# A change to a kernel

A Trainium2 kernel in raw Bass. Each change is traced through the code before it is run; then its result is given, and at the end why.

## The inputs

From the reference program:

~~~python
D_MODEL = 1024
BATCH = 1
SEQ = 256
DEPTH = 2
GRID_W = 64
CTX_LEN = 256
EPS = 1e-6
N_MOD = 6
DN_QK_HEADS = 8
DN_V_HEADS = 16
DN_HEAD_DIM = 128
DN_REP = DN_V_HEADS // DN_QK_HEADS
DN_KEY_W = DN_QK_HEADS * DN_HEAD_DIM
DN_VAL_W = DN_V_HEADS * DN_HEAD_DIM
DN_CONV_W = 2 * DN_KEY_W + DN_VAL_W
DN_IN_W = DN_CONV_W + DN_VAL_W + 4 * DN_V_HEADS
DN_CONV = 5
DN_CHUNK = 64
ATT_Q_HEADS = 8
ATT_KV_HEADS = 2
ATT_GROUP = ATT_Q_HEADS // ATT_KV_HEADS
ATT_HEAD_DIM = 128
ATT_Q_W = ATT_Q_HEADS * ATT_HEAD_DIM
ATT_KV_W = ATT_KV_HEADS * ATT_HEAD_DIM
ATT_IN_W = ATT_Q_W + 2 * ATT_KV_W
ATT_BLOCK = 128
ROPE_THETA = 10000.0
PEER_HEADS = 8
PEER_N_KEYS = 128
PEER_N_EXPERTS = PEER_N_KEYS * PEER_N_KEYS
PEER_QUERY_DIM = 256
PEER_HALF = PEER_QUERY_DIM // 2
PEER_TOPK = 16
PEER_TOKEN_BLOCK = 128
N_DN_LAYERS = (DEPTH + 1) // 2
N_ATT_LAYERS = DEPTH // 2
N_EVEN = (DEPTH + 1) // 2
N_ODD = DEPTH // 2
A_GROUPS = 4
A_CHUNK = 128
A_WIDTH = D_MODEL // 2
B_HEADS = 8
D_FF = 2816
def setup_inputs(seed=0):
    out = dict(first_inputs(seed))
    for name, value in second_inputs(seed + 1).items():
        if name != "x":
            out[name + "_2"] = value
    return out
def setup_inputs(seed=0):
    import zlib
    import numpy as np
    out = dict(_drawn_inputs(seed))
    spreads = {}
    factors = {'norm1_g': 5.161,
     'norm2_g': 4.017,
     'dn_norm_g': 6.973,
     'att_qn_g': 8.0,
     'att_kn_g': 8.0,
     'ev_q_norm_2': 8.0,
     'ev_k_norm_2': 8.0,
     'ev_v_norm_2': 3.838,
     'od_a_re_2': 64.0,
     'od_a_im_2': 18.418,
     'od_log_dt_2': 20.508,
     'od_b_re_2': 31.416,
     'od_b_im_2': 30.04,
     'od_c_re_2': 31.424,
     'od_c_im_2': 31.088,
     'ffn_conv_b_2': 3.439}
    for name, (base, spread) in spreads.items():
        noise = np.random.default_rng([zlib.crc32(name.encode()), seed]).standard_normal(out[name].shape)
        drawn = base * np.exp(spread * noise) if base else spread * noise
        out[name] = jnp.asarray(drawn.astype(out[name].dtype))
    for name, factor in factors.items():
        out[name] = (out[name] * factor).astype(out[name].dtype)
    return out
~~~

## The kernel

This version passes the check below. Parts that the changes do not touch are left out, as marked.

~~~python
import itertools
from contextlib import ExitStack
import numpy as np
import concourse.bass as bass
import concourse.mybir as mybir
F32 = mybir.dt.float32
BF16 = mybir.dt.bfloat16
U32 = mybir.dt.uint32
ALU = mybir.AluOpType
ACT = mybir.ActivationFunctionType
AX = mybir.AxisListType.X
MUL, ADD, SUB = ALU.mult, ALU.add, ALU.subtract
# ... lines 13 to 36 left out
    off, at = {}, 0
# ... lines 38 to 46 left out
    def up(self, name=None):
        self.n += self.step
        if name is not None:
            self.values[name] = self.n
        return self.sem, self.step
    def now(self):
        return self.sem, self.n
    def at(self, name):
        return self.sem, self.values[name] if self.total else 1
# ... lines 56 to 64 left out
        self.bufs, self.landed = bufs, landed
# ... lines 66 to 81 left out
    def free(self, key, count):
        self.freed[key] = count.now()
# ... lines 84 to 88 left out
        psum = ctx.enter_context(nc.psum_tensor("psum", [128, 8, 512], F32))
        self.banks = [psum[:, b, :] for b in range(8)]
        self.X = self.tensor("x_res", 4 * 1024).rearrange("p (t d) -> p t d", t=4)
        self.ring = Ring([self.tensor(f"ring{n}", 2048) for n in range(3)], [self.lane(f"ring{n}_landed") for n in range(3)])
# ... lines 93 to 95 left out
        self.cv = self.tensor("consts", self.nconst)
# ... lines 97 to 132 left out
        self.P, self.V, self.S, self.G = (k.count(f"{n}_{name}") for n in ("pe", "dve", "act", "pool"))
        self.before = k.stages[-1] if k.stages else None
# ... lines 135 to 157 left out
    def turn(self, e, out, in_):
        n = in_.shape[0]
        return e.transpose(out, in_, self.k.const("ident")[0:n, 0:n])
def load_block(k, e, key, W, k0, nk, n0, nw):
    src = W[k0 * 128:(k0 + nk) * 128, n0:n0 + nw].rearrange("(k p) n -> p k n", p=128)
    k.ring.load(e, key, lambda a: a[:, 0:nk * nw].rearrange("p (k n) -> p k n", k=nk), src)
class TokenProj:
    def __init__(self, st, name, hT, KC, W, N, ntile, done, banks=None, base=0):
        self.st, self.name, self.hT, self.KC, self.W, self.N = st, name, hT, KC, W, N
        self.ntile, self.done, self.base = ntile, done, base
        self.banks = list(range(8)) if banks is None else banks
# ... lines 169 to 177 left out
        for (n0, nw), (k0, nk) in list(itertools.product(self.cols(), self.rows()))[a:b]:
            load_block(self.st.k, e, (self.st.name, self.name, n0, k0), self.W, k0, nk, self.base + n0, nw)
    def pe(self, e, first=0):
        ring, P, nb = self.st.k.ring, self.st.P, len(self.banks)
        for n0, nw in self.cols()[first:]:
# ... lines 183 to 201 left out
    def __init__(self, st, name, hT, KC, W, N, nt, done, banks, base=0):
        self.st, self.name, self.hT, self.KC, self.W, self.N = st, name, hT, KC, W, N
        self.nt, self.done, self.banks, self.base = nt, done, banks, base
# ... lines 205 to 209 left out
        for n0 in range(0, self.N, 256):
            load_block(self.st.k, e, (self.st.name, self.name, n0), self.W, 0, self.KC, self.base + n0, 256)
    def pe(self, e, between=None):
        ring, P, nb = self.st.k.ring, self.st.P, len(self.banks)
        for n0 in range(0, self.N, 256):
# ... lines 215 to 244 left out
        st, S = self.st, self.st.S
# ... lines 246 to 255 left out
        st, S = self.st, self.st.S
# ... lines 257 to 267 left out
        st, V = self.st, self.st.V
# ... lines 269 to 283 left out
        st, V = self.st, self.st.V
# ... lines 285 to 302 left out
        for _ in range(self.BUSY):
# ... lines 304 to 318 left out
    def __init__(self, st, name, pieces, banks=(0, 1, 2, 3)):
        self.st, self.name, self.banks = st, name, banks
        self.groups = []
        for src, dst, marks in pieces:
# ... lines 323 to 334 left out
        for g, (src, dst, m, marks) in enumerate(self.groups):
# ... lines 336 to 343 left out
        src, dst, m, marks = self.groups[g]
# ... lines 345 to 359 left out
        self.rows = k.al(128)
# ... lines 361 to 384 left out
        src = k.i["ada_w"][l][k0 * 128:(k0 + 4) * 128, n * 512:(n + 1) * 512].rearrange("(k p) n -> p k n", p=128)
# ... lines 386 to 399 left out
        k.gates = [k.lane(f"gates{l}_stored") for l in range(2)]
        k.al(128)
        self.ring = Ring([k.al(2048) for _ in range(8)], [k.lane(f"ada_ring{n}_landed") for n in range(8)])
        k.rings.append(self.ring)
        self.rows, self.bias, self.bcol = k.al(2048), k.al(128), k.al(16)
# ... lines 405 to 418 left out
        k, P, V = self.k, self.P, self.V
# ... lines 420 to 438 left out
        k, V = self.k, self.V
# ... lines 440 to 454 left out
class DeltaNet(Stage):
    def __init__(self, k):
# ... lines 457 to 459 left out
        self.qT, self.kT, self.kt = k.al2(4, 512), k.al2(4, 512), k.al3(4, 4, 128)
        self.vt = k.al3(4, 8, 128)
# ... lines 462 to 467 left out
        self.gates = k.al3(4, 2, 32)
# ... lines 469 to 479 left out
        self.rows = k.al2(2, 32)
# ... lines 481 to 489 left out
        self.bufs = {(hg, d): [k.al3(1, 4, 128)[:, 0] for _ in range(8)] for hg in range(2) for d in range(2)}
        self.pads = [k.al(520).rearrange("p (s t) -> p s t", s=2) for _ in range(2)]
        self.cvs = [k.al(512) for _ in range(2)]
# ... lines 493 to 499 stand in the diff
        self.blocks = {ch: b[0].rearrange("p h m -> p (h m)").rearrange("p (l h m) -> p l h m", l=4, h=4)
                       for ch, b in self.bufs.items()}
# ... lines 502 to 508 left out
# ... lines 509 to 515 stand in the diff
        self.l_crow = k.lane("mod_rows_landed")
        self.l_gc = k.lane("decay_sums_stored")
        self.l_rb = {ch: k.lane(f"decay_rows{ch[0]}{ch[1]}_landed") for ch in self.chains}
# ... lines 519 to 528 stand in the diff
        for half in range(2):
            jobs = self.jobs(half)
            for j in range(0, 16, 2):
                load_block(self.k, e, ("dn", "in", half, j), self.W, 0, 8, jobs[j][1] * 128, 256)
                if half == 0 and j == 0:
                    self.sp_late(e, 0, 0)
                elif j > 2:
# ... lines 536 to 552 stand in the diff
                for c in (self.P, self.V, self.S, self.G):
# ... lines 554 to 565 left out
    def sp_rows(self, e, half, i, ch):
        n, tok, h0 = self.place(half, ch, i)
        near, plain = self.decay_in(i, ch)
        flat = lambda a: a.rearrange("p h m -> p (h m)")
        lane = self.l_rb[ch]
        if i:
            e.wait_ge(*self.S.at((half, i - 1, ch, "x")))
        e.dma_start(flat(plain), self.gc_d[n, ch[1], h0:h0 + 4].rearrange("h t -> (h t)").partition_broadcast(128)).then_inc(*lane.up())
        for b, r in enumerate(self.quarters()):
            e.dma_start(flat(near)[r], self.gn_d[n, ch[1], b, h0:h0 + 4].rearrange("h t -> (h t)").partition_broadcast(32),
                        ).then_inc(*lane.up((half, i)))
# ... lines 577 to 592 left out
        k, G = self.k, self.G
# ... lines 594 to 615 left out
    def pool(self, e):
        k, i, G = self.k, self.k.i, self.G
# ... lines 618 to 626 left out
        e.dma_start(self.rows[:, 0, :], i["dn_a_log"][0].rearrange("a b -> (a b)").partition_broadcast(128)).then_inc(*self.l_alog.up())
        e.dma_start(self.rows[:, 1, :], i["dn_dt_bias"][0].rearrange("a b -> (a b)").partition_broadcast(128)).then_inc(*self.l_alog.up("l"))
# ... lines 629 to 635 stand in the diff
            for n, v in enumerate((1, 0)):
# ... lines 637 to 639 left out
    def pe(self, e):
        k, P, ring = self.k, self.P, self.k.ring
# ... lines 642 to 650 left out
        for k0 in (0, 4):
            e.wait_ge(*ring.ready(("dn", "gates", k0)))
            ws.append(ring.buf(("dn", "gates", k0))[:, 0:256].rearrange("p (k n) -> p k n", k=4) if ring.slot else None)
        for q in range(4):
            for a in range(2):
                m = e.matmul(k.banks[4][64 * a:64 * a + 64, :], ws[a][:, q, :], self.hT[:, 4 * a + q, :], start=q == 0, stop=q == 3,
                             tile_position=(0, 64 * a))
        m.then_inc(*P.up("gp"))
        for k0 in (0, 4):
            ring.free(("dn", "gates", k0), P)
# ... lines 661 to 680 stand in the diff
                if j:
                    self.pe_rows(e, half, j - 1)
                if j < len(self.LATE[half]):
                    self.pe_late(e, half, j)
                if half == 0 and j == 8:
                    self.pe_sums(e)
# ... lines 687 to 697 stand in the diff
            for c in (self.V, self.S, self.G):
# ... lines 699 to 701 left out
                e.wait_ge(*self.V.at(("zg", half, 3 - q, 512)))
# ... lines 703 to 710 stand in the diff
            e.wait_ge(*self.S.at(("oT", half)))
# ... lines 712 to 739 left out
    def pe_mod(self, e, half, j):
        b = self.k.banks[3]
        if j and j % 4 == 0 and j <= len(self.LATE[half]):
            e.wait_ge(*self.V.at(("arow", half, j - 1)))
            for q in range(4):
                m = e.matmul(b[32 * q:32 * q + 32, :], self.k.const("sel32"), self.arows[q], start=True, stop=True,
                             tile_position=(0, 32 * q))
            m.then_inc(*self.P.up(("fin", half, j // 4 - 1)))
        if half and j == 0:
            e.wait_ge(*self.l_crow.at("c0"))
            self.turn(e, b[:, 0:32], self.crow[0:32, :]).then_inc(*self.P.up("cols0"))
        if half and j == 13:
            e.wait_ge(*self.l_crow.at("c1"))
            e.wait_ge(*self.V.at(("fin", 1, 2)))
            self.turn(e, b[:, 0:64], self.crow[0:64, :]).then_inc(*self.P.up("cols1"))
    def pe_rows(self, e, half, j):
        if half == 0 and j == 1:
            e.wait_ge(*self.V.at("gate"))
# ... lines 758 to 775 stand in the diff
    def pe_sums(self, e):
        e.wait_ge(*self.V.at("g"))
        e.wait_ge(*self.S.at(("rows", 0, 6)))
        for n in range(4):
            for d in range(2):
                for w, name in enumerate((("le", "ge")[d], ("gt", "lt")[d], "ones", ("mid0", "mid1")[d])):
# ... lines 782 to 784 left out
    def act(self, e):
        k, S = self.k, self.S
# ... lines 787 to 791 left out
        e.activation(self.sp_, self.g, ACT.Abs, bias=0.0, scale=1.0).then_inc(*S.up())
        e.wait_ge(*S.now())
        e.activation(self.sp_, self.sp_, ACT.Exp, bias=0.0, scale=-1.0).then_inc(*S.up("sp1"))
        e.wait_ge(*self.V.at("sp2"))
        e.activation(self.sp_, self.sp_, ACT.Ln, bias=0.0, scale=1.0).then_inc(*S.up("sp3"))
        e.wait_ge(*self.V.at("g"))
        for n in range(4):
            e.activation(self.be[:, n], self.gates[:, n, :, 0:16], ACT.Sigmoid, bias=0.0, scale=1.0).then_inc(*S.up("be"))
# ... lines 800 to 807 stand in the diff
                    for m in range(2):
# ... lines 809 to 817 stand in the diff
                    for t in range(4):
                        for w, dst in enumerate((self.egc, self.erl, self.egl)):
                            e.activation(dst[:, t], bv[:, t, :, w, :], ACT.Exp, bias=0.0, scale=1.0).then_inc(*S.up("sums"))
                    for dst, sign in ((self.gcs, 1.0), (self.ngc, -1.0)):
                        for t in range(4):
                            e.activation(dst[:, t], bv[:, t, :, 3, :], ACT.Copy, bias=0.0, scale=sign).then_inc(*S.up("gcs"))
                e.wait_ge(*self.P.at(("cv", half, j)))
# ... lines 825 to 840 stand in the diff
            for n0 in (0, 512):
# ... lines 842 to 849 left out
            for t in range(4):
                e.wait_ge(*self.P.at(("oT", half, t, 4)))
                e.activation(self.oT[:, 4:8, t * 128:(t + 1) * 128], k.banks[t * 2 + 1].rearrange("p (h n) -> p h n", h=4),
                             ACT.Copy, bias=0.0, scale=k.vc[:, 88:89]).then_inc(*S.up(("oT", half)))
    def act_rows(self, e, half, j):
        S = self.S
        kind, c, n = self.jobs(half)[j]
        tb = self.k.banks[4 + j % 4]
        e.wait_ge(*self.P.at(("rw", half, j)))
        if kind != "v":
            ss = self.ssq if kind == "q" else self.ssk
            for t in range(4):
                if t:
                    e.wait_ge(*S.now())
                e.activation(self.sqs, tb[:, t * 128:(t + 1) * 128], ACT.Square, bias=0.0, scale=1.0,
                             accum_out=ss[:, t, n:n + 1]).then_inc(*S.up(("rows", half, j)))
        if kind != "q":
            dst = self.kt if kind == "k" else self.vt
            e.activation(dst[:, :, n, :], tb.rearrange("p (t d) -> p t d", t=4), ACT.Copy, bias=0.0,
                         scale=1.0).then_inc(*S.up(("rows", half, j)))
    def dve(self, e):
        k, V = self.k, self.V
# ... lines 872 to 883 left out
        for n in range(4):
            e.tensor_tensor(self.g[:, n], self.gates[:, n, :, 16:32], self.r4[1], ADD).then_inc(*V.up("dt"))
# ... lines 886 to 891 left out
            e.scalar_tensor_tensor(self.g[:, n], self.g[:, n], -1.0, self.r4[0], MUL, MUL).then_inc(*V.up("g"))
# ... lines 893 to 898 stand in the diff
                if half == 0 and j == 8:
# ... lines 900 to 909 left out
                e.wait_ge(*self.S.at(("evac", half, j)))
                if j >= 2:
                    e.wait_ge(*self.P.at(("rw", half, j - 2)))
                e.tensor_scalar(acc, p[:, :, 0:256], self.cw[:, c, 0:1], None, MUL).then_inc(*V.up())
# ... lines 914 to 923 stand in the diff
# ... lines 924 to 958 left out
    def place(self, half, ch, i):
        hg, d = ch
        n = ((0, 1, 2, 3) if d == 0 else (1, 0, 3, 2))[i]
        return n, slice(n * 128, (n + 1) * 128), half * 8 + hg * 4
    def near(self):
        out = []
        for other in range(2):
            for b in range(4):
                c = b ^ other
                out.append((slice(32 * b, 32 * b + 32), slice(32 * c, 32 * c + 32), slice(32 * other, 32 * other + 32)))
        for a in range(2):
            out.append((slice(64 * a, 64 * a + 64), slice(64 - 64 * a, 128 - 64 * a), slice(64, 128)))
        return out
# ... lines 972 to 982 left out
    def two(self, ch):
        b = 2 * (ch[0] * 2 + ch[1])
        return self.k.banks[b], self.k.banks[b + 1]
    PHASES, LAG = 24, 12
    def in_turns(self, program, e, half, behind=()):
        first, second = (program(e, half, self.chains[a:a + 2]) for a in (0, 2))
        behind = iter(behind)
        for n in range(4 * self.PHASES + self.LAG):
            if n < 4 * self.PHASES:
                next(first)
            if n >= self.LAG:
# ... lines 994 to 999 stand in the diff
        e.wait_ge(*self.V.at((half, 3, self.chains[1], "S")))
        for k0 in (0, 4):
            key = (self.name, z.name, 0, k0)
            e.wait_ge(*ring.ready(key))
            w = ring.buf(key).rearrange("p (k n) -> p k n", k=4)
            for t in range(4):
                for q in range(4):
                    m = e.matmul(z.bank(t, 0), self.hT[:, k0 + q, t * 128:(t + 1) * 128], w[:, q, :], start=k0 + q == 0,
                                 stop=k0 + q == 7)
                    if q == 1:
                        yield
                m.then_inc(*P.up((z.name, t, 0) if k0 else None))
                yield
            ring.free(key, P)
# ... lines 1014 to 1019 stand in the diff
            for ch in pair:
                n = self.place(half, ch, i)[0]
# ... lines 1022 to 1041 stand in the diff
                m.then_inc(*P.up(key("qk", ch)))
            yield
            for l in range(1, 5):
                for ch in pair:
                    Tc, Pc, Dc, Xc = self.small[ch]
                    X = wide(self.two(ch)[0][:, 256:384])
                    e.wait_ge(*G.at(key(f"lev{l}", ch)))
                    e.wait_ge(*V.at(key(f"P{l - 1}", ch)))
                    for h in range(4):
                        for r in self.quarters():
                            m = e.matmul(X[r, h, :], self.blocks[ch][r, l - 1, h, :], Pc[r, h, :], start=True, stop=True,
                                         tile_position=(r.start, r.start))
# ... lines 1054 to 1077 left out
            for h in range(4):
                for ch in pair:
                    D, Pc, X = self.bufs[ch][1], self.small[ch][1], wide(self.two(ch)[0][:, 256:384])
# ... lines 1081 to 1089 left out
            for h in range(4):
                for ch in pair:
                    Tc, Xc, Y = self.small[ch][0], self.small[ch][3], wide(self.two(ch)[0][:, 384:512])
                    for src, dst in self.corners(5, ch[1]):
                        m = e.matmul(Y[dst, h, :], Tc[dst, h, :], Xc[dst, h, :], start=True, stop=True,
                                     tile_position=(dst.start, dst.start))
# ... lines 1096 to 1101 left out
            for h in range(4):
                for ch in pair:
                    (src, dst), = self.corners(6, ch[1])
                    Pm, b0 = self.bufs[ch][4], self.two(ch)[0]
                    m = e.matmul(wide(b0[:, 256:512])[dst, h, :], Pm[dst, h, dst], self.k.const("ident")[dst, dst], start=True, stop=True,
                                 tile_position=(dst.start, dst.start))
# ... lines 1108 to 1112 left out
            for h in range(4):
                for ch in pair:
                    (src, dst), = self.corners(6, ch[1])
                    D, Pm, b0 = self.bufs[ch][1], self.bufs[ch][4], self.two(ch)[0]
                    m = e.matmul(wide(b0[:, 0:256])[dst, h, :], D[src, h, 64:128], Pm[src, h, src], start=True, stop=True,
                                 tile_position=(src.start, dst.start))
# ... lines 1119 to 1123 left out
            for h in range(4):
                for ch in pair:
                    (src, dst), = self.corners(6, ch[1])
                    T, X, b0 = *self.turned(ch), self.two(ch)[0]
                    m = e.matmul(wide(b0[:, 0:256])[dst, h, :], T[dst, h, :], X[dst, h, :], start=True, stop=True,
                                 tile_position=(dst.start, dst.start))
# ... lines 1130 to 1132 left out
            for ch in pair:
                Pm, M1 = self.bufs[ch][4], self.bv[ch] if first else self.bufs[ch][6]
                b1 = self.two(ch)[1]
# ... lines 1136 to 1141 stand in the diff
                for h in range(4):
# ... lines 1143 to 1145 left out
            for ch in pair if not first else ():
                b0, tok = self.two(ch)[0], self.place(half, ch, i)[1]
                Sv = self.bufs[ch][7].rearrange("p h n -> p (h n)")
# ... lines 1149 to 1153 left out
            for ch in pair:
                DT, T, b1 = self.bufs[ch][2], self.bufs[ch][3], self.two(ch)[1]
# ... lines 1156 to 1160 left out
            for ch in pair:
                D, T, b0 = self.bufs[ch][1], self.bufs[ch][3], self.two(ch)[0]
                e.wait_ge(*G.at(key("kr", ch)))
                e.wait_ge(*V.at(key("O", ch)))
                for h in range(4):
# ... lines 1166 to 1176 stand in the diff
        e.wait_ge(*self.l_rb[ch].at((half, i)))
        for h in range(4):
            a, c = h0 + h, ch[1]
            e.activation(near[:, h, :], near[:, h, :], ACT.Relu, bias=self.ngc[:, n, c, a:a + 1], scale=1.0).then_inc(*self.S.up())
            e.activation(plain[:, h, :], plain[:, h, :], ACT.Relu, bias=self.gcs[:, n, c, a:a + 1], scale=-1.0,
                         ).then_inc(*self.S.up((half, i, ch, "x")))
    def act_decay(self, e, half, i, ch, name):
        n = 1 if name == "DT" else 0
        if i:
            e.wait_ge(*self.P.at((half, i - 1, ch, "o" if n else "S")))
        e.wait_ge(*self.S.at((half, i, ch, "x")))
        e.activation(self.bufs[ch][1 + n], self.decay_in(i, ch)[n], ACT.Exp, bias=0.0, scale=-1.0).then_inc(*self.S.up((half, i, ch, name)))
    def act_chain(self, e, half, pair):
        P, V, S, G = self.P, self.V, self.S, self.G
        wide = lambda a: a.rearrange("p (h n) -> p h n", h=4)
        for i in range(4):
            first = i == 0
            key = lambda name, ch: (half, i, ch, name)
# ... lines 1195 to 1203 stand in the diff
            yield
            for l in range(1, 5):
                for ch in pair:
                    e.wait_ge(*P.at(key(f"X{l}", ch)))
                    e.activation(self.small[ch][3], wide(self.two(ch)[0][:, 256:384]), ACT.Copy, bias=0.0,
# ... lines 1209 to 1225 left out
            for ch in pair:
                (src, dst), = self.corners(6, ch[1])
                T, X = self.turned(ch)
# ... lines 1229 to 1243 left out
            for ch in pair:
                if i < 3:
                    self.act_near(e, half, i + 1, ch)
# ... lines 1247 to 1249 left out
    def pool_chain(self, e, half, pair):
# ... lines 1251 to 1266 stand in the diff
                for a, b in ((1, 2), (2, 5)):
# ... lines 1268 to 1273 left out
            for ch in pair:
                D, DT = self.bufs[ch][1], self.bufs[ch][2]
                e.tensor_tensor(D[:, :, 32:128], D[:, :, 32:128], beta(ch, 96), MUL).then_inc(*G.up(key("Db", ch)))
                e.wait_ge(*S.at(key("DT", ch)))
                e.tensor_tensor(DT, DT, rep(self.masks(ch[1])[0]), MUL).then_inc(*G.up(key("DTm", ch)))
                yield
            yield
# ... lines 1281 to 1286 stand in the diff
                e.wait_ge(*V.at(key("P4", ch)))
                if first:
# ... lines 1289 to 1300 left out
            for ch in pair:
                hg, d = ch
# ... lines 1303 to 1320 left out
    def pool_values(self, e, half, i, ch):
        n, tok, h0 = self.place(half, ch, i)
        e.tensor_tensor(self.bv[ch], self.vt[:, n, ch[0] * 4:ch[0] * 4 + 4, :],
                        self.be[:, n, ch[1], h0:h0 + 4].unsqueeze(2).to_broadcast([128, 4, 128]), MUL).then_inc(*self.G.up((half, i, ch, "bv")))
    def dve_mod(self, e, half, j):
        k, P, V, b = self.k, self.P, self.V, self.k.banks[3]
# ... lines 1327 to 1330 left out
            e.tensor_tensor(self.gb[m % 2], b, self.gb[m % 2], ADD).then_inc(*V.up(("fin", half, m)))
# ... lines 1332 to 1344 left out
    def dve_keys(self, e, half, j):
        V, S = self.V, self.S
# ... lines 1347 to 1350 left out
        elif j == 10:
            for n, ss in enumerate((self.ssq, self.ssk)):
# ... lines 1353 to 1355 left out
            e.tensor_scalar(self.ssq, self.ssq, float(128 ** (-0.5)), None, MUL).then_inc(*V.up())
# ... lines 1357 to 1365 stand in the diff
    def dve_chain(self, e, half, pair):
        P, V, S, G = self.P, self.V, self.S, self.G
        rep = lambda a: a.unsqueeze(1).to_broadcast([128, 4, 128])
        both = lambda a: a.rearrange("p (h n) -> p h n", h=2).unsqueeze(2).to_broadcast([128, 2, 2, 128])
        four = lambda a: a.rearrange("p (h r) n -> p h r n", h=2)
        v4 = lambda b: b.rearrange("p (h n) -> p h n", h=4)
        for i in range(4):
            first, fresh = i == 0, i in (0, 2)
            key = lambda name, ch: (half, i, ch, name)
            def col(a, ch):
                n, tok, h0 = self.place(half, ch, i)
                return a[:, n, ch[1], h0:h0 + 4].unsqueeze(2).to_broadcast([128, 4, 128])
# ... lines 1378 to 1386 stand in the diff
                e.wait_ge(*V.now())
# ... lines 1388 to 1396 left out
            for l in range(1, 5):
                yield
                for ch in pair:
                    Tc, Pc, Dc, Xc = self.small[ch]
                    e.wait_ge(*P.at(key(f"Y{l}", ch)))
                    e.tensor_tensor(Pc, Pc, v4(self.two(ch)[0][:, 384:512]), SUB).then_inc(*V.up(key(f"P{l}", ch)))
                    e.wait_ge(*V.now())
# ... lines 1404 to 1410 stand in the diff
                    DT = self.bufs[ch][2]
                    e.wait_ge(*P.at(key("qk", ch)))
                    e.wait_ge(*G.at(key("DTm", ch)))
                    e.tensor_tensor(four(DT), four(DT), both(self.two(ch)[1][:, 0:256]), MUL).then_inc(*V.up(key("DTq", ch)))
                yield
            yield
            if not first:
# ... lines 1418 to 1458 left out
                    e.tensor_copy(St, v4(b0)).then_inc(*V.up(key("S", ch)))
# ... lines 1460 to 1462 left out
                    e.tensor_tensor(St, St, v4(b0), ADD).then_inc(*V.up(key("S", ch)))
# ... lines 1464 to 1468 left out
    def act_first(self, e):
        st, S = self.st, self.st.S
        for n in self.pairs():
            if n:
                e.wait_ge(*S.at(("n_sq", 0)))
            e.activation(self.sq, st.k.X[:, self.tiles[n], :], ACT.Square, bias=0.0, scale=1.0,
                         accum_out=self.var[:, n:n + 1]).then_inc(*S.up(("n_sq", n)))
            e.wait_ge(*st.V.at(("n_mean", n)))
            v = self.var[:, n:n + 2]
            e.activation(v, v, ACT.Sqrt, bias=0.0, scale=1.0).then_inc(*S.up(("n_sd", n)))
        self.features(e, 0, range(4))
# ... lines 1480 to 1483 left out
        st, S = self.st, self.st.S
# ... lines 1485 to 1491 left out
        st, V = self.st, self.st.V
# ... lines 1493 to 1530 left out
        for half in range(2):
# ... lines 1532 to 1543 left out
        self.jobs = [(c, 0, 1 if c // 2 < self.alone else nt) for c in range(16)] + [(c, 1, nt) for c in range(2 * self.alone)]
# ... lines 1545 to 1605 left out
        k, P, V, S = self.k, self.P, self.V, self.S
        self.enter(e)
        key = (self.name, "sk")
# ... lines 1609 to 1639 left out
        for kind in "qs":
# ... lines 1641 to 1643 left out
        k, P, V, S = self.k, self.P, self.V, self.S
# ... lines 1645 to 1649 left out
        if kind in ("q", "qa", "qb"):
# ... lines 1651 to 1679 left out
        for half in range(2):
# ... lines 1681 to 1684 left out
        k, P, V, S = self.k, self.P, self.V, self.S
# ... lines 1686 to 1703 left out
        k, P, V, S = self.k, self.P, self.V, self.S
# ... lines 1705 to 1743 left out
        for kind in "qs":
# ... lines 1745 to 1747 left out
        k, P, S = self.k, self.P, self.S
# ... lines 1749 to 1763 left out
        for half in range(2):
# ... lines 1765 to 1770 left out
        e.activation(b, b, ACT.Exp, bias=0.0, scale=1.0, accum_out=self.sm[u % 4]).then_inc(*self.S.up(("exp", u)))
# ... lines 1772 to 1791 left out
        k, P, V, S = self.k, self.P, self.V, self.S
# ... lines 1793 to 1797 left out
        for _ in self.dve_choose(e, 0):
# ... lines 1799 to 1801 left out
        for _ in self.dve_choose(e, 1):
# ... lines 1803 to 1824 left out
        for _ in range(n):
# ... lines 1826 to 1828 left out
        V, g = self.V, 16 * u + s
# ... lines 1830 to 1837 left out
        V, S, c = self.V, self.S, slice(2 * q, 2 * q + 2)
# ... lines 1839 to 1848 left out
        k, V = self.k, self.V
# ... lines 1850 to 1859 left out
        V, wrk = self.V, self.wrk[:, 0:n]
# ... lines 1861 to 1873 left out
        P, V, S = self.P, self.V, self.S
# ... lines 1875 to 1925 left out
    e.activation(st, st, ACT.Sqrt, bias=0.0, scale=1.0).then_inc(*S.up((name, "sd")))
# ... lines 1927 to 1929 left out
        self.st, self.place, self.width, self.values, self.scale, self.put = st, place, width, values, scale, put
# ... lines 1931 to 1933 left out
        st, P, V, S = self.st, self.st.P, self.st.V, self.st.S
# ... lines 1935 to 1958 left out
        st, P, V, S = self.st, self.st.P, self.st.V, self.st.S
# ... lines 1960 to 1976 left out
        st, P, V, S = self.st, self.st.P, self.st.V, self.st.S
# ... lines 1978 to 1996 left out
    PE = {18: {6: 1, 8: 1, 10: 1, 12: 1}, **{u: {1: 1, 4: 1, 7: 1, 10: 1, 13: 1} for u in range(20, 24)}, 24: {1: 1, 4: 1, 7: 1, 10: 1},
          25: {4: 2, 9: 2, 13: 1, 14: 1}, 26: {6: 1, 8: 1, 10: 1, 12: 1}, 27: {15: 1}, **RUN}
# ... lines 1999 to 3107 left out
class S5(Stage):
    def __init__(self, k):
# ... lines 3110 to 3118 left out
        T = k.tables
# ... lines 3120 to 3198 left out
    def pool(self, e):
        T, V, P, G = self.k.tables, self.V, self.P, self.G
# ... lines 3201 to 3207 left out
    def two(self, a):
        return a.unsqueeze(1).to_broadcast([128, 2, 256])
# ... lines 3210 to 3331 left out
~~~

## The check

Each version is built for the chip and then run in the instruction-level simulator with its race detector on. The run must end, and the outputs must be finite and agree with the reference within bounds. A version can fail by a data race, a semaphore race, a deadlock, NaN or inf, wrong values, a read of memory that it has not written, or a refusal by the build. The simulator fills memory that was never written with NaN and refuses most reads of bytes that still belong to an earlier tile.

## Change 1, to the kernel above

~~~diff
--- before.py
+++ after.py
@@ -493,7 +493,9 @@
         self.sqs = k.al(128)
         self.rb = [[k.arena[:, work + 16384 + 1024 * d + 512 * n:work + 16896 + 1024 * d + 512 * n].rearrange("p (h m) -> p h m", h=4)
                     for n in range(2)] for d in range(2)]
-        self.chains = list(self.bufs)
+        self.chains = [(1, 0), (1, 1), (0, 0), (0, 1)]
+        self.kk = {(hg, n): self.bufs[hg, n][6].rearrange("p h m -> p (h m)")[:, 0:256] if n < 2 else
+                   self.vt[:, n - 2, hg * 4:hg * 4 + 2, :].rearrange("p h m -> p (h m)") for hg in range(2) for n in range(4)}
         self.bv = {ch: k.al3(1, 4, 128)[:, 0] for ch in self.chains}
         self.small = {ch: [b[n].rearrange("p h m -> p (h m)")[:, a:a + 128].rearrange("p (h m) -> p h m", h=4)
                            for n, a in ((3, 0), (3, 128), (3, 256), (5, 0))] for ch, b in self.bufs.items()}
@@ -509,7 +511,7 @@
         k.top = work + 16384
         self.gs = [k.al(1024) for _ in range(2)]
         self.z = [TokenProj(self, f"z{h}", self.hT, 8, self.W, 1024, 4,
-                            lambda t, n0, h=h: self.S.at(("z", h, t, n0)), base=4096 + h * 1024) for h in range(2)]
+                            lambda t, n0, h=h: self.S.at(("z", h, t, n0)), banks=[4, 5, 6, 7, 0, 1, 2, 3], base=4096 + h * 1024) for h in range(2)]
         self.l_lev, self.l_cw, self.l_alog = k.lane("lev_landed"), k.lane("dnconv_landed"), k.lane("alog_landed")
         self.l_gs = k.lane("dn_gate_rows_landed")
         self.l_gb = [k.lane(f"late_ada_bias{n}_landed") for n in range(2)]
@@ -519,10 +521,13 @@
     LATE = [[(0, 4), (0, 5), (0, 6), (0, 7), (0, 8), (0, 9), (0, 10), (0, 11)],
             [(1, 0), (1, 1), (1, 2), (1, 3), (1, 6), (1, 7), (1, 8), (1, 9), (1, 4), (1, 5), (1, 10), (1, 11)]]
     def job_bank(self, j):
-        return self.k.banks[j % 3 if j < 12 else j % 4]
+        return self.k.banks[j % 3 if j < 12 else j % 2]
+    def row_bank(self, j):
+        return self.k.banks[4 + j % 4 if j < 10 else 4 if j == 10 else 2 if j < 15 else 7]
+    EARLY = 13
     def jobs(self, half):
         return [("q", half * 4 + n, n) for n in range(4)] + [("k", 8 + half * 4 + n, n) for n in range(4)] + \
-               [("v", 16 + half * 8 + n, n) for n in range(8)]
+               [("v", 16 + half * 8 + n, n) for n in (4, 5, 6, 7, 0, 1, 2, 3)]
     def sp(self, e):
         for k0 in (0, 4):
             load_block(self.k, e, ("dn", "gates", k0), self.W, k0, 4, 6144, 64)
@@ -536,17 +541,20 @@
                     self.sp_late(e, half, j - 2)
             if half == 0:
                 self.sp_sums(e)
-            e.wait_ge(*self.V.at(("fin", half, len(self.LATE[half]) // 4 - 1)))
-            for ch in self.chains:
+            e.wait_ge(*self.P.at(("arow", half, len(self.LATE[half]) - 1)))
+            for ch in self.chains[0:2]:
+                self.sp_rows(e, half, 0, ch)
+            e.wait_ge(*self.V.at("cols1" if half else ("fin", 0, 1)))
+            for ch in self.chains[2:4]:
                 self.sp_rows(e, half, 0, ch)
             self.z[half].sp(e, 0, 3)
             e.wait_ge(*self.P.at(("rw", half, 15)))
             for i in range(1, 4):
                 for ch in self.chains:
                     hg, d = ch
-                    if hg or i > 1:
-                        e.wait_ge(*self.S.at((half, i - 1 + hg, (1 - hg, d), "DT")))
-                        e.wait_ge(*self.S.at((half, i - 1 + hg, (1 - hg, d), "D")))
+                    if not hg or i > 1:
+                        e.wait_ge(*self.S.at((half, i - hg, (1 - hg, d), "DT")))
+                        e.wait_ge(*self.S.at((half, i - hg, (1 - hg, d), "D")))
                     self.sp_rows(e, half, i, ch)
             self.z[half].sp(e, 3)
             if half == 0:
@@ -629,7 +637,8 @@
         for half in range(2):
             self.pool_late(e, half)
             e.wait_ge(*self.S.at("sums"))
-            self.in_turns(self.pool_chain, e, half)
+            for _ in self.in_turns(self.pool_chain, e, half):
+                pass
             self.meet(e, G, ("chain", half))
             e.wait_ge(*k.gates[0].at("all"))
             e.wait_ge(*self.V.at(("unit", half)))
@@ -661,20 +670,23 @@
         for half in range(2):
             if half:
                 self.meet(e, P, "half")
+            z = self.pe_z_first(e, half)
+            turns = self.in_turns(self.pe_chain, e, half, z)
             for j, (kind, c, n) in enumerate(self.jobs(half)):
                 key = ("dn", "in", half, j // 2 * 2)
                 if j % 2 == 0:
                     e.wait_ge(*ring.ready(key))
-                if j == 15:
-                    e.wait_ge(*self.V.at("cols1" if half else ("fin", 0, 1)))
-                elif j >= 3:
-                    e.wait_ge(*self.S.at(("evac", half, j - 3)))
+                if j >= 3:
+                    e.wait_ge(*self.S.at(("evac", half, j - 2 if j >= 14 else j - 3)))
                 w = ring.buf(key).rearrange("p (k n) -> p k n", k=8)
                 for q in range(8):
                     m = e.matmul(self.job_bank(j), w[:, q, j % 2 * 128:(j % 2 + 1) * 128], self.hT[:, q, :], start=q == 0, stop=q == 7)
-                m.then_inc(*P.up(("cv", half, j)))
-                if j % 2:
-                    ring.free(key, P)
+                    if q == 7:
+                        m.then_inc(*P.up(("cv", half, j)))
+                        if j % 2:
+                            ring.free(key, P)
+                    if j >= self.EARLY and q % 2:
+                        next(turns)
                 if half == 0 and j == 0:
                     self.pe_gates(e)
                 self.pe_mod(e, half, j)
@@ -687,11 +699,14 @@
                 if half == 0 and j == 9:
                     e.wait_ge(*self.S.at("gcs"))
                     self.turn(e, k.banks[6][:, 0:128], self.gcs.rearrange("p n d h -> p (n d h)")).then_inc(*P.up("gcr"))
-                if j >= 11 and j < 15:
-                    self.pe_keys(e, half, j - 11)
+                if j in (11, 12):
+                    for n in (2, 3) if j == 11 else (0, 1):
+                        self.pe_keys(e, half, n)
+            for _ in range(3):
+                next(turns)
             self.pe_rows(e, half, 15)
-            z = self.pe_z_first(e, half)
-            self.in_turns(self.pe_chain, e, half, z)
+            for _ in turns:
+                pass
             P.mark(("chain", half))
             for _ in z:
                 pass
@@ -703,8 +718,8 @@
             for t in range(4):
                 for h0 in (0, 4):
                     b = t * 2 + h0 // 4
-                    if b >= 4:
-                        e.wait_ge(*self.S.at(("z", half, b - 4, 512)))
+                    if b < 4:
+                        e.wait_ge(*self.S.at(("z", half, b, 512)))
                     for h in range(4):
                         m = self.turn(e, k.banks[b][:, h * 128:(h + 1) * 128], self.O[:, t, h0 + h, :])
                     m.then_inc(*P.up(("oT", half, t, h0)))
@@ -758,18 +773,22 @@
         e.wait_ge(*self.S.at(("silu", half, j)))
         if half == 0 and j == 10:
             e.wait_ge(*self.V.at("gcr"))
-        if j >= 12:
-            e.wait_ge(*(self.S if j % 2 else self.V).at(("kTe", half, j - 12)))
+        if j == 15:
+            e.wait_ge(*self.V.at((half, 0, self.chains[1], "DTq")))
+        elif j >= 12:
+            e.wait_ge(*self.S.at(("rows", half, j - 1)))
+        elif j == 11:
+            e.wait_ge(*self.S.at(("evac", half, 11)))
         elif j >= 4:
-            e.wait_ge(*self.S.at(("rows", half, j - 4)))
+            e.wait_ge(*self.S.at(("rows", half, j - 2 if j == 10 else j - 4)))
         kind, c, n = self.jobs(half)[j]
         src = self.qT[:, n, :] if kind == "q" else self.cvs[j % 2]
         for t in range(4):
-            m = self.turn(e, self.k.banks[4 + j % 4][:, t * 128:(t + 1) * 128], src[:, t * 128:(t + 1) * 128])
+            m = self.turn(e, self.row_bank(j)[:, t * 128:(t + 1) * 128], src[:, t * 128:(t + 1) * 128])
         m.then_inc(*self.P.up(("rw", half, j)))
     def pe_keys(self, e, half, n):
         e.wait_ge(*self.V.at(("kts", half)))
-        e.wait_ge(*self.S.at(("rows", half, 8 + n)))
+        e.wait_ge(*self.S.at(("rows", half, (10, 9, 6, 7)[n])))
         for t in range(4):
             m = self.turn(e, self.k.banks[4 + n][:, t * 128:(t + 1) * 128], self.kt[:, t, n, :])
         m.then_inc(*self.P.up(("kT", half, n)))
@@ -800,8 +819,8 @@
         for half in range(2):
             if half:
                 self.meet(e, S, "half")
-            jobs = self.jobs(half)
-            for j, (kind, c, n) in enumerate(jobs):
+            turns = self.in_turns(self.act_chain, e, half)
+            for j, (kind, c, n) in enumerate(self.jobs(half)):
                 if j:
                     self.act_rows(e, half, j - 1)
                 if j == 10:
@@ -809,9 +828,10 @@
                         e.wait_ge(*self.V.at(("ssr", half, m)))
                         ss = (self.ssq, self.ssk)[m]
                         e.activation(ss, ss, ACT.Sqrt, bias=0.0, scale=1.0).then_inc(*S.up(("ssd", half, m)))
-                if j in (13, 15):
-                    e.wait_ge(*self.P.at(("kT", half, j - 12)))
-                    e.activation(self.kT[:, j - 12, :], k.banks[j - 8], ACT.Copy, bias=0.0, scale=1.0).then_inc(*S.up(("kTe", half, j - 12)))
+                if j in (11, 12):
+                    h = 3 if j == 11 else 1
+                    e.wait_ge(*self.P.at(("kT", half, h)))
+                    e.activation(self.kT[:, h, :], k.banks[4 + h], ACT.Copy, bias=0.0, scale=1.0).then_inc(*S.up(("kTe", half, h)))
                 if half == 0 and j == 8:
                     e.wait_ge(*self.P.at("sums"))
                     bv = k.banks[6].rearrange("p (n d w h) -> p n d w h", n=4, d=2, w=4)
@@ -825,16 +845,28 @@
                 e.wait_ge(*(self.V.at(("conv", half, j - 2)) if j >= 2 else self.V.at(("pads", half))))
                 e.activation(self.pads[j % 2][:, :, 2:258], self.job_bank(j).rearrange("p (s t) -> p s t", s=2), ACT.Copy,
                              bias=0.0, scale=1.0).then_inc(*S.up(("evac", half, j)))
+                early = j - self.EARLY + 1
+                if early in (0, 1, 2):
+                    next(turns)
+                    next(turns)
+                elif early == 3:
+                    next(turns)
                 e.wait_ge(*self.V.at(("conv", half, j)))
                 dst = self.qT[:, n, :] if kind == "q" else self.cvs[j % 2]
                 e.activation(dst, self.cvs[j % 2], ACT.Silu, bias=0.0, scale=1.0).then_inc(*S.up(("silu", half, j)))
-            e.wait_ge(*k.gates[half].at("all"))
+                if early == -1:
+                    self.act_first(e, half, self.chains[0:2])
+                elif early == 2:
+                    e.wait_ge(*k.gates[half].at("all"))
+                    self.act_first(e, half, self.chains[2:4])
+                if early in (0, 1, 2):
+                    next(turns)
+                    next(turns)
+            for _ in range(3):
+                next(turns)
             self.act_rows(e, half, 15)
-            for ch in self.chains:
-                self.act_near(e, half, 0, ch)
-                for name in ("D", "DT"):
-                    self.act_decay(e, half, 0, ch, name)
-            self.in_turns(self.act_chain, e, half)
+            for _ in turns:
+                pass
             self.meet(e, S, ("chain", half))
             e.wait_ge(*self.V.at(("om", half)))
             e.activation(self.st, self.st, ACT.Sqrt, bias=0.0, scale=1.0).then_inc(*S.up(("osd", half)))
@@ -893,6 +925,7 @@
         for half in range(2):
             if half:
                 self.meet(e, V, "half")
+            turns = self.in_turns(self.dve_chain, e, half)
             for p in self.pads:
                 e.memset(p, 0.0).then_inc(*V.up(("pads", half)))
             for j, (kind, c, n) in enumerate(self.jobs(half)):
@@ -914,10 +947,16 @@
                 for w in range(1, 5):
                     e.wait_ge(*V.now())
                     e.scalar_tensor_tensor(acc, p[:, :, w:w + 256], self.cw[:, c, w:w + 1], acc, MUL, ADD).then_inc(*V.up(("conv", half, j)))
+                    if j >= self.EARLY - 1 and w in (1, 3):
+                        next(turns)
                 if j < len(self.LATE[half]):
                     e.wait_ge(*self.P.at(("arow", half, j)))
                     e.tensor_copy(self.arows[j % 4], k.banks[3]).then_inc(*V.up(("arow", half, j)))
-            self.in_turns(self.dve_chain, e, half)
+                if self.EARLY - 1 <= j < 15:
+                    next(turns)
+                    next(turns)
+            for _ in turns:
+                pass
             self.meet(e, V, ("chain", half))
             e.wait_ge(*V.now())
             O = self.O
@@ -994,6 +1033,7 @@
                 next(second)
             if n > 4 * self.PHASES:
                 next(behind, None)
+            yield
     def pe_z_first(self, e, half):
         ring, P, z = self.k.ring, self.P, self.z[half]
         e.wait_ge(*self.V.at((half, 3, self.chains[0], "S")))
@@ -1014,6 +1054,7 @@
     def pe_chain(self, e, half, pair):
         P, V, S, G = self.P, self.V, self.S, self.G
         wide = lambda a: a.rearrange("p (h n) -> p h n", h=4)
+        late = pair[0] != self.chains[0]
         for i in range(4):
             first = i == 0
             key = lambda name, ch: (half, i, ch, name)
@@ -1022,20 +1063,25 @@
                 bv = self.two(ch)[0][:, 0:256].rearrange("p (q n) -> p q n", q=2)
                 if not first:
                     e.wait_ge(*V.at((half, i - 1, ch, "S")))
-                if first:
-                    e.wait_ge(*S.at(("rows", half, 15)))
-                    e.wait_ge(*S.at(("kTe", half, 3)))
-                    e.wait_ge(*V.at(("kTe", half, 2)))
-                for rows, cols, at in self.near():
-                    for q in range(2):
-                        kq = self.kT[:, ch[0] * 2 + q, n * 128:(n + 1) * 128]
-                        m = e.matmul(bv[rows, q, at], kq[:, rows], kq[:, cols], start=True, stop=True, tile_position=(0, rows.start))
-                m.then_inc(*P.up(key("kk", ch)))
+                elif late:
+                    e.wait_ge(*S.at(("rows", half, 14) if ch[1] else ("evac", half, 14)))
+                else:
+                    e.wait_ge(*S.at(("kTe", half, 1)))
+                    e.wait_ge(*V.at(("kTe", half, 0)))
+                if i % 2 == 0:
+                    for rows, cols, at in self.near():
+                        for q in range(2):
+                            kq = self.kT[:, ch[0] * 2 + q, n * 128:(n + 1) * 128]
+                            m = e.matmul(bv[rows, q, at], kq[:, rows], kq[:, cols], start=True, stop=True, tile_position=(0, rows.start))
+                    m.then_inc(*P.up(key("kk", ch)))
                 yield
             for ch in pair:
                 b1, tok = self.two(ch)[1], self.place(half, ch, i)[1]
                 if not first:
                     e.wait_ge(*V.at((half, i - 1, ch, "O")))
+                elif late:
+                    e.wait_ge(*S.at(("evac", half, 15)))
+                    e.wait_ge(*V.at("cols1" if half else ("fin", 0, 1)))
                 for q in range(2):
                     m = e.matmul(b1[:, q * 128:(q + 1) * 128], self.kT[:, ch[0] * 2 + q, tok], self.qT[:, ch[0] * 2 + q, tok],
                                  start=True, stop=True)
@@ -1136,6 +1182,7 @@
                 if first:
                     e.wait_ge(*G.at(key("bv", ch)))
                     e.wait_ge(*V.at(key("DTq", ch)))
+                    e.wait_ge(*S.at(("rows", half, 15)))
                 else:
                     e.wait_ge(*V.at(key("vb", ch)))
                 e.wait_ge(*S.at(key("P6", ch)))
@@ -1166,11 +1213,18 @@
                     m = e.matmul(b0[:, h * 128:(h + 1) * 128], D[:, h, :], T[:, h, :], start=True, stop=True)
                 m.then_inc(*P.up(key("S", ch)))
                 yield
-    def keys(self, ch):
-        return self.bufs[ch][6].rearrange("p h n -> p (h n)")[:, 0:256].rearrange("p (q n) -> p q n", q=2)
+    def keys(self, half, i, ch):
+        return self.kk[ch[0], self.place(half, ch, i)[0]].rearrange("p (q n) -> p q n", q=2)
+    def keys_mark(self, half, i, ch):
+        return self.S.at((half, i - 1, (ch[0], 1 - ch[1]), "kk") if i % 2 else (half, i, ch, "kk"))
     def turned(self, ch):
         return [self.bufs[ch][n].rearrange("p h n -> p (h n)")[:, a:a + 256].rearrange("p (h n) -> p h n", h=4)
                 for n, a in ((3, 0), (5, 128))]
+    def act_first(self, e, half, pair):
+        for ch in pair:
+            self.act_near(e, half, 0, ch)
+            for name in ("D", "DT"):
+                self.act_decay(e, half, 0, ch, name)
     def act_near(self, e, half, i, ch):
         n, tok, h0 = self.place(half, ch, i)
         near, plain = self.decay_in(i, ch)
@@ -1195,9 +1249,13 @@
             for ch in pair:
                 if not first:
                     self.act_decay(e, half, i, ch, "D")
-                e.wait_ge(*P.at(key("kk", ch)))
-                e.activation(self.keys(ch), self.two(ch)[0][:, 0:256].rearrange("p (q n) -> p q n", q=2), ACT.Copy, bias=0.0,
-                             scale=1.0).then_inc(*S.up(key("kk", ch)))
+                if i % 2 == 0:
+                    e.wait_ge(*P.at(key("kk", ch)))
+                    if i:
+                        e.wait_ge(*G.at((half, 1, (ch[0], 0), "bv")))
+                        e.wait_ge(*G.at((half, 1, (ch[0], 1), "bv")))
+                    e.activation(self.keys(half, i, ch), self.two(ch)[0][:, 0:256].rearrange("p (q n) -> p q n", q=2), ACT.Copy, bias=0.0,
+                                 scale=1.0).then_inc(*S.up(key("kk", ch)))
                 yield
             for ch in pair if not first else ():
                 self.act_decay(e, half, i, ch, "DT")
@@ -1251,16 +1309,15 @@
         P, V, S, G = self.P, self.V, self.S, self.G
         rep = lambda a: a.unsqueeze(1).to_broadcast([128, 4, 128])
         four = lambda a: a.rearrange("p (h r) n -> p h r n", h=2)
+        late = pair[0] != self.chains[0]
         for i in range(4):
             first = i == 0
             key = lambda name, ch: (half, i, ch, name)
             beta = lambda ch, w: self.be[:, self.place(half, ch, i)[0], ch[1], half * 8 + ch[0] * 4:half * 8 + ch[0] * 4 + 4].unsqueeze(
                 2).to_broadcast([128, 4, w])
             for ch in pair if first else ():
-                e.wait_ge(*V.at(("fin", half, len(self.LATE[half]) // 4 - 1)))
-                e.wait_ge(*S.at(("rows", half, 15)))
+                e.wait_ge(*S.at(key("x", ch)))
                 e.memset(self.bufs[ch][4], 0.0).then_inc(*G.up(key("zero", ch)))
-                self.pool_values(e, half, 0, ch)
             for ch in pair:
                 Dc, lev = self.small[ch][2], self.lev[:, ch[1]]
                 e.wait_ge(*V.at(key("Dc", ch)))
@@ -1281,6 +1338,9 @@
             yield
             yield
             yield
+            for ch in pair if first else ():
+                e.wait_ge(*S.at(("rows", half, 15 if late else 11)))
+                self.pool_values(e, half, 0, ch)
             yield
             for ch in pair:
                 Pm, Pc = self.bufs[ch][4], self.small[ch][1]
@@ -1357,9 +1417,10 @@
             for m in range(4):
                 e.tensor_tensor(self.kt[:, m], self.kt[:, m], self.ssk[:, m, :].unsqueeze(2).to_broadcast([128, 4, 128]), MUL,
                                 ).then_inc(*V.up(("kts", half)))
-        if j in (12, 14):
-            e.wait_ge(*self.P.at(("kT", half, j - 12)))
-            e.tensor_copy(self.kT[:, j - 12, :], self.k.banks[j - 8]).then_inc(*V.up(("kTe", half, j - 12)))
+        if j in (11, 12):
+            h = 2 if j == 11 else 0
+            e.wait_ge(*self.P.at(("kT", half, h)))
+            e.tensor_copy(self.kT[:, h, :], self.k.banks[4 + h]).then_inc(*V.up(("kTe", half, h)))
     def dve_turn(self, e, src, dst):
         a, b = (x.rearrange("p h n -> p (h n)") for x in (src, dst))
         return e.transpose(b, a)
@@ -1378,9 +1439,10 @@
             sm = lambda a: a.unsqueeze(2).to_broadcast([128, 2, 2, a.shape[2]])
             for ch in pair:
                 Tc, Pc, Dc, Xc = self.small[ch]
-                D, kk = self.bufs[ch][1], self.keys(ch)
+                D, kk = self.bufs[ch][1], self.keys(half, i, ch)
                 n, tok, h0 = self.place(half, ch, i)
-                e.wait_ge(*S.at(key("kk", ch)))
+                e.wait_ge(*self.keys_mark(half, i, ch))
+                e.wait_ge(*S.at(key("D", ch)))
                 if not first:
                     e.wait_ge(*P.at((half, i - 1, ch, "S")))
                 e.tensor_tensor(four(Dc), four(D[:, :, 0:32]), sm(kk[:, :, 0:32]), MUL).then_inc(*V.up())
@@ -1404,7 +1466,7 @@
                     self.dve_turn(e, Pc, Tc).then_inc(*V.up(key(f"T{l}", ch)))
                 ch = pair[(l + 1) % 2]
                 if l < 3:
-                    D, kk = self.bufs[ch][1], self.keys(ch)
+                    D, kk = self.bufs[ch][1], self.keys(half, i, ch)
                     e.wait_ge(*G.at(key("Db", ch)))
                     e.tensor_tensor(four(D[:, :, 32:128]), four(D[:, :, 32:128]), sm(kk[:, :, 32:128]), MUL).then_inc(*V.up(key("Dk", ch)))
                 else:
~~~

### Trace

1. Hunks in order.
- Setup: `self.chains` becomes (1,0),(1,1),(0,0),(0,1). New `self.kk` holds key products in `bufs[..][6]` for n<2 and in `vt` slots for n=2,3.
- z projection: banks reordered to 4,5,6,7,0,1,2,3.
- `job_bank`: j>=12 uses j % 2. New `row_bank`: 4+j%4 below 10, bank 4 at 10, bank 2 for 11..14, bank 7 at 15. `EARLY` is 13, and the v jobs run 4..7 then 0..3.
- `sp`: row loads start by pairs, and the ring waits swap hg.
- `pool`, `pe`, `act`, `dve`: `in_turns` becomes a generator, in `pe`, `act` and `dve` advanced inside the job loop.
- `pe` oT: waits are on z for b<4.
- `pe_rows`: new waits, writes `row_bank(j)`. `pe_keys`: waits on rows (10,9,6,7)[n], writes banks 4+n, now called at j=11 (n=2,3) and j=12 (n=0,1).
- `act`: kTe at 11 and 12, first decays early. `act_first` and `keys_mark` are new.
- `pe_chain`, `act_chain`, `pool_chain`, `dve_chain`: kk is computed on even i only; late pair waits are added.
- `dve_keys`: kTe at 11 and 12.

2. Job banks. Does any projection overwrite an unevacuated bank? j=11 uses bank 2 (last j=8) and waits evac 8. j=12 uses bank 0 (last j=9), waits evac 9. j=13 uses bank 1 (last j=10), waits evac 10. j=14 uses bank 0 (last j=12), and `j - 2 if j >= 14` gives evac 12. j=15 uses bank 1 (last 13), waits evac 13. All match. ACT evacuates through the same `self.job_bank(j)`.

3. Row banks, writer side. Row 8 goes to bank 4, row 9 to bank 5, row 10 to bank 4 again with a wait on rows 8. Row 11 goes to bank 2 after evac 11. Rows 12, 13, 14 go to bank 2 after rows j-1. Row 15 goes to bank 7 after `DTq` of chain (1,1), whose b1 is bank 7, so the qk product there has been consumed. The writer's waits fit `row_bank`, provided "rows j" really means that `row_bank(j)` was read.

4. Row banks, reader side. The reader is `act_rows`, printed in full and touched by no hunk (the act hunk ends at its call site and the next hunk is in `dve`). It has `tb = self.k.banks[4 + j % 4]`. By hand:
- j=9: writer 5, reader 5. Agrees.
- j=10: writer bank 4, reader 4+2 = bank 6.
- j=11: writer bank 2, reader bank 7.
- j=12: writer 2, reader 4. j=13: writer 2, reader 5. j=14: writer 2, reader 6.
- j=15: writer 7, reader 7. Agrees.
So for jobs 10 to 14 ScalarE reads a bank that its `rw` wait does not cover. These are v jobs, so the copy fills `vt[:, :, n, :]` with something other than the transposed values. That alone gives wrong values; the ordering on those banks must be followed too.

5. First mismatch in time, half 0, j=10. On TensorE at iteration 11: projection 11, then `pe_rows(e, 0, 10)` waits silu 10, V "gcr" and rows 8, writes bank 4, and increments ("rw", 0, 10). `LATE[0]` has 8 entries, so no `pe_late`. Next is `pe_keys(e, 0, 2)`: it waits V ("kts", 0) and S ("rows", 0, 6), then transposes into `self.k.banks[4 + n]` = bank 6. On ScalarE at iteration 11: `act_rows(e, 0, 10)` waits ("rw", 0, 10), then reads all 512 columns of bank 6 into `vt`.

6. Is there an order between the ACT read of bank 6 and the PE write of bank 6? ACT's wait is satisfied by rw 10, which precedes the kT 2 transposes, so the read is not held until after them. PE's waits before kT 2 name rows 6 and kts, both older than rows 10. Could kts imply rows 10? kts scales `kt`, filled by jobs 4..7, and DVE's kTe step at j=11 itself waits for kT 2. Some lines of `dve_keys` are left out, but the printed ("ssd") activations that feed it come in ACT iteration 10, before act_rows(10) is issued in iteration 11. Nothing printed orders the two. After rw 10 fires, PE continues straight to bank 6 while ACT begins its bank 6 read: same bank, all quadrants. The Trainium skill (PSUM page) says that TensorE writing and ScalarE reading one bank and quadrant at once is a collision the hardware does not arbitrate.

7. Further accesses to bank 6: DVE at iteration 11 waits kT 2 and runs `e.tensor_copy(self.kT[:, h, :], self.k.banks[4 + h])` with h=2, also bank 6. That read is not ordered with the ACT read either; by the same page, two engine reads of one bank also collide.

8. Does the fault stop the run sooner by other means? Bank 6 in half 0 already holds the decay sums and the gcr turn, so the early ACT read finds written, finite data. No NaN is forced there. The address is legal.

9. Key transposes and deadlock, half 0. ACT iteration 11 waits kT 3 before evac 11. PE issues kT 3 in iteration 11 needing rows 7 and kts, neither needing evac 11 if kts belongs to iteration 10 of DVE; the placement of `dve_keys` in that loop is not printed. Iteration 12: kT 0 waits rows 10 and kT 1 waits rows 9, and ACT issues rows 10 in iteration 11 before its own kT 3 wait. No cycle appears. `pe_rows(11)` needs silu 11 and evac 11, both issued by ACT in iteration 11.

10. Later reads of the same kind. act_rows(12) reads bank 4 at ACT iteration 13, while kT 0 in bank 4 is copied by DVE in its iteration 12 and chain (1,0) later writes kk into bank 4 from PE iteration 13. That chain waits S kTe 1 and V kTe 0, not rows 12. act_rows(13) reads bank 5, where qk of chain (1,0) lands, waited for nowhere by row 13. More unordered pairs.

11. Key-product sharing. For n=2,3 `self.kk` sits in `vt[:, n-2]`, tokens 0 and 1. It is written at i=2 after both `bv` of i=1, so both token blocks of that head group have been consumed. The odd trip reads through `keys_mark`, which names the other direction's even trip: d=0 at i=1 has n=1 and d=1 at i=0 has n=1. That agrees. D is waited for separately by the new `S.at(key("D", ch))`.

12. Weighing. `act_rows` still reads 4 + j % 4 while PE writes `row_bank(j)`. The values would be wrong at the end, but the earliest event is in half 0 around job 10: ScalarE reads bank 6 with nothing ordering it against the key transposes TensorE writes there. The race detector is expected to report this long before any output comparison. Wrong values are the second possibility, if that pair escaped detection.

Verdict before the run: it fails with a data race (chance of passing: 2 in 100).

### Result

The version failed with a data race.

~~~text
PsumBankConflict: PSUM bank conflict (core 0): Activation READ(psum) and the earlier PE WRITE(psum) both use PSUM bank 6, partitions 0-31, and nothing orders them: the earlier instruction is PE instruction #348 and engine Activation is only synchronized with PE instructions through #344.
Prior Instruction I-1197 :  PE Matmult out=[dt.float32@psum_set+3456:[[4096, 128], [1, 128]]] in=[dt.float32@consts_set:[[1108, 128], [1, 128]], dt.float32@arena_set+9984:[[41500, 128], [1, 128]]] start_tensor_calc=True stop_tensor_calc=True is_transpose=True tile_size=(128, 128) tile_position=(0, 0)  update:S[pe_dn]++1
Current Instruction I-25733 : ACT Activation wait:S[pe_dn]>=54 out=[dt.float32@arena_set+11008:[[41500, 128], [1024, 4], [1, 128]]] in=[dt.float32@psum_set+3072:[[4096, 128], [1, 512]], 0, 1, 0] func=ActivationFunctionType.Copy  update:S[act_dn]++1
~~~

## Trying a fix

Step 4 found this fault. The ACT copy reads offset 3072, which is bank 6, after row 10. PE #348 writes 3456, the last quarter of that bank, for key transpose 2, while ACT is synchronized only through #344. The reader needs `row_bank(j)`.

~~~diff
--- before.py
+++ after.py
@@ -887,5 +887,5 @@
         S = self.S
         kind, c, n = self.jobs(half)[j]
-        tb = self.k.banks[4 + j % 4]
+        tb = self.row_bank(j)
         e.wait_ge(*self.P.at(("rw", half, j)))
         if kind != "v":
~~~

ScalarE now reads the bank its `rw` wait covers. Row 10 leaves bank 4 before key transpose 0, which waits rows 10; rows 11 to 14 share bank 2 in turn; row 15 stays on bank 7. Banks 6 and 7 then depend on rows 6 and 7, as `pe_keys` states. No space or count changes. The remaining risk is a hidden second fault in the early turns or in left-out lines. Chance of passing: 88 in 100.

The patched version deadlocked.

~~~text
DeadlockException: Deadlock detected!
simulate(): machine quiescent with 29 timeline(s) still parked — deadlock:
  core 0 I-15981: parked on SemWait { wait: SyncWait { sync_type: semaphore, id: 127, ant_name: Some("act_dn"), wait_mode: sem_ge_imm, wait_value: Some(187), wait_reg: None }, receive_overhead_ns: 11 }
  core 0 I-162: parked on SemWait { wait: SyncWait { sync_type: semaphore, id: 125, ant_name: Some("pe_dn"), wait_mode: sem_ge_imm, wait_value: Some(97), wait_reg: None }, receive_overhead_ns: 0 }
  core 0 I-1698: parked on SemWait { wait: SyncWait { sync_type: semaphore, id: 127, ant_name: Some("act_dn"), wait_mode: sem_ge_imm, wait_value: Some(184), wait_reg: None }, receive_overhead_ns: 12 }
[cut]
~~~

### A second try, on top of the first

The first fault is gone; a deadlock it hid now shows. The list is cut. SP's `pe_dn` 97 is likely `rw` 15, PE's `act_dn` 184 likely `P5` of (1,0), and 187 likely `kk` of (0,1). Turn counts: before job 15 DVE has taken turns 0 to 11; `w in (1, 3)` puts 12 and 13 inside convolution 15. The late pair starts at turn 12, so DVE needs both its `kk` there. ScalarE takes only turn 12, `kk` of (0,0), before silu 15; `kk` of (0,1) follows at turn 13. Silu 15 waits for convolution 15, which closes the cycle. The change's condition in `dve` lacks an upper bound. Convolution 15 must end before those turns; moving ScalarE's turn instead would leave DVE turns inside it.

~~~diff
--- before.py
+++ after.py
@@ -948,5 +948,5 @@
                     e.wait_ge(*V.now())
                     e.scalar_tensor_tensor(acc, p[:, :, w:w + 256], self.cw[:, c, w:w + 1], acc, MUL, ADD).then_inc(*V.up(("conv", half, j)))
-                    if j >= self.EARLY - 1 and w in (1, 3):
+                    if self.EARLY - 1 <= j < 15 and w in (1, 3):
                         next(turns)
                 if j < len(self.LATE[half]):
~~~

Convolution 15 now needs only evac 15, row 13 and its own steps, so silu 15, row 15 and then `kk` of (0,1) can follow. Turns 12 and 13 are taken by the closing loop, so the total of turns stays and early turns 0 to 11 remain. `DTq` of (1,1), needed by row 15, should lie within those. The risk is a later fault in the shared key products or half 1, which no run has reached. Chance of passing: 77 in 100.

The patched version passed the check.

The run confirms that both faults are gone, in both halves, in the simulator; the patched version was not run on a chip. The first hunk alone deadlocked; the second was not run alone, and by itself it leaves the reader's banks as change 1 had them. The second hunk gives up the overlap of two VectorE turns with job 15, perhaps one too many. "Convolution 15 must end before those turns" says too much: `kk` of (0,0) precedes silu 15, so whether turn 12 had to move rests on left-out lines. The order "silu 15, row 15 and then `kk` of (0,1)" is wrong: TensorE takes turns 12 to 14 before `pe_rows(e, half, 15)`, and ScalarE takes turn 13 before `act_rows(e, half, 15)`, so `kk` of (0,1) comes before row 15 on both.

## Why change 1 failed

By the message and the PSUM page of the Trainium skill, accesses of two engines to one bank and quadrant must be ordered. Before change 1 reader and writer shared one formula, and `pe_keys` waited for rows 8+n, the latest row in bank 4+n before the key transposes; row 12+n came there later, after `kTe` n.

The second fault has its own rule: when an engine waits in the middle of work whose end its supplier awaits, the supplier must issue the awaited result before that. Here the supplier is ScalarE, which waits for `("conv", half, j)` before silu. Before change 1 no chain turn stood inside a convolution: TensorE, ScalarE and VectorE each called `in_turns` after the job loop.

A chip would be harmed by the first fault: the page gives a hardware collision error with wrong reads, and, collision or not, the code fills `vt` from the wrong banks for jobs 10 to 14 (not run). The circular wait holds a chip as well, since it lies in the program's own waits (not run there).

The trace in hindsight. The verdict was right about the first run. Steps 4 to 6 decided it, and the message settles the missing order that step 6 took partly from left-out lines.

Step 1 is false in "the ring waits swap hg": those lines in `sp` wait on the Activation marks "DT" and "D" before `sp_rows`, not on the ring.

Step 9 says "No cycle appears" after following iterations 11 and 12 only. The second run showed a deadlock later in the loop, at job 15, where the turns of the late pair begin; no step counted turns per engine, so the trace missed that fault.

Step 10 is false in calling the pairs it names unordered. TensorE issues `kk` and `qk` of chain (1,0) during projection 13, before the transposes of rows 12 and 13, so the `rw` waits of `act_rows` for those rows cover both writes, and `kk` itself waits for the copy of kT 0.

The extra pair of step 7 and the wrong values of step 4 were not reported by any run. The patched version has neither, since its reader uses `row_bank`.

To carry over. When a change gives a PSUM writer a new bank map, compute writer bank and reader bank for each index, including readers the diff leaves alone, and check that the next access by another engine to each bank and quadrant read is ordered after that read, by its own wait or through another engine's. When it also interleaves two programs, count the turns each engine has taken at every wait, and check that what a turn needs is issued before the supplier waits for the work around that turn.
